# A change to a kernel

A Trainium2 kernel in raw Bass for eight cores. Each change is traced through the code before it is run; then its result is given, and at the end why.

## The inputs

From the reference program:

~~~python
D_MODEL = 1024
BATCH = 8
SEQ = 2048
DEPTH = 1
DEC_BATCH = 128
DEC_SEQ = 4
PAST_LEN = 16384
PAGE_SIZE = 128
N_META = 16
POOL_WIDTH = D_MODEL // 2
POOL_WINDOWS = (2, 4, 8, 16)
POOL_GROUPS = len(POOL_WINDOWS)
POOL_GROUP_DIM = POOL_WIDTH // POOL_GROUPS
POOL_BUF = max(POOL_WINDOWS) - 1
GLA_HEADS = 4
GLA_WIDTH = D_MODEL // 2
GLA_DV = GLA_WIDTH // GLA_HEADS
GLA_DK = GLA_DV // 2
GLA_KW = GLA_HEADS * GLA_DK
GLA_GATE_RANK = 16
GLA_TAU = 16.0
GLA_CHUNK = 64
D_FF = -(-8 * D_MODEL // (3 * 256)) * 256
EPS = 1e-6
_IN_SIZES = (POOL_WIDTH, GLA_KW, GLA_KW, GLA_WIDTH, GLA_WIDTH, GLA_GATE_RANK, D_MODEL, D_MODEL)
IN_DIM = sum(_IN_SIZES)
IN_SPLIT_IDX = tuple(int(s) for s in np.cumsum(_IN_SIZES)[:-1])
kernel_name = 'hybrid_pool_gla_gated_decoder_step'
def setup_inputs(seed: int = 0) -> dict:
    key = jax.random.key(seed)
    ks = jax.random.split(key, 20)
    f32 = jnp.float32
    nrm = lambda k, s, sc: jax.random.normal(k, s, f32) * sc
    return {
        'x_prompt': nrm(ks[0], (BATCH, SEQ, D_MODEL), 1.0),
        'x_sample': nrm(ks[1], (DEC_BATCH, DEC_SEQ, D_MODEL), 1.0),
        'state_pool': nrm(ks[2], (DEPTH, DEC_BATCH, POOL_BUF, POOL_WIDTH), 1.0),
        'state_gla': nrm(ks[3], (DEPTH, DEC_BATCH, GLA_HEADS, GLA_DK, GLA_DV), 1.0),
        'meta_tokens': nrm(ks[4], (N_META, D_MODEL), 1.0),
        'g_mix': 1.0 + nrm(ks[5], (DEPTH, D_MODEL), 0.05),
        'w_in': nrm(ks[6], (DEPTH, D_MODEL, IN_DIM), D_MODEL ** -0.5),
        'w_gk_up': nrm(ks[7], (DEPTH, GLA_GATE_RANK, GLA_KW), GLA_GATE_RANK ** -0.5),
        'b_gk': nrm(ks[8], (DEPTH, GLA_KW), 0.01),
        'w_pool_group': nrm(ks[9], (DEPTH, POOL_GROUPS, POOL_GROUP_DIM, POOL_GROUP_DIM), POOL_GROUP_DIM ** -0.5),
        'pool_scale': 1.0 + nrm(ks[10], (DEPTH, POOL_WIDTH), 0.1),
        'w_pool_proj': nrm(ks[11], (DEPTH, POOL_WIDTH, D_MODEL), POOL_WIDTH ** -0.5),
        'g_gla_norm': 1.0 + nrm(ks[12], (DEPTH, GLA_DV), 0.05),
        'w_gla_proj': nrm(ks[13], (DEPTH, GLA_WIDTH, D_MODEL), GLA_WIDTH ** -0.5),
        'w_out': nrm(ks[14], (DEPTH, D_MODEL, D_MODEL), D_MODEL ** -0.5),
        'g_ffn': 1.0 + nrm(ks[15], (DEPTH, D_MODEL), 0.05),
        'w_ffn_in': nrm(ks[16], (DEPTH, D_MODEL, 2 * D_FF), D_MODEL ** -0.5),
        'w_ffn_out': nrm(ks[17], (DEPTH, D_FF, D_MODEL), D_FF ** -0.5),
        'g_final': 1.0 + nrm(ks[18], (D_MODEL,), 0.05),
    }
~~~

## The kernel

This version passes the check below. Parts that the changes do not touch are left out, as marked.

~~~python
import numpy as np
from contextlib import ExitStack
import concourse.bass as bass
import concourse.mybir as mybir
from concourse.bass_utils import run_bass_kernel_spmd
F32 = mybir.dt.float32
BF16 = mybir.dt.bfloat16
AF = mybir.ActivationFunctionType
ALU = mybir.AluOpType
AX = mybir.AxisListType
D = 1024
NH = 4
DK = 64
DV = 128
DFF = 2816
EPS = 1e-6
SR = 80
NS = 64
PT = 1024
MC = PT + SR
SC = PT
MG = PT + NS
FF_GROUPS = [(0, 6), (6, 8), (14, 8)]
NRING = 4
NX = 3
C_ID = 0
C_MA = 128
C_MAS = 256
C_SEG = 336
C_D0 = 354
C_D0S = 866
C_GN = 946
C_GK = 1074
C_BG = 1202
C_PS = 1204
C_NB = 1208
NCS = 1210
BLK = {'S': (SC, SR), 'T': (SC, NS), 'A': (0, 512), 'B': (512, 512), 'X': (0, 364), 'Y': (364, 364), 'Z': (728, 360)}
UNITS = {0: ['S', 0, 1, 2, 3, 4, 5, 6, 7], 1: [0, 1, 2, 3, 4, 5, 6, 7]}
COLS = {0: ['X', 'Y', 'Z'], 1: ['A', 'B']}
def ucol(u):
    return (SC, SR, 8) if u == 'S' else (u * 128, 128, u)
def mcol(u):
    return (SC, NS, 8) if u == 'S' else (u * 128, 128, u)
def units_in(p, blk):
    c0, n = BLK[blk]
    return [u for u in UNITS[p] if mcol(u)[0] < c0 + n and mcol(u)[0] + mcol(u)[1] > c0]
def blocks_of(p, u):
    return [b for b in COLS[p] if u in units_in(p, b)]
# ... lines 50 to 58 left out
    same = (seg[:, None] == seg[None, :]) & (seg[:, None] >= 0)
# ... lines 60 to 70 left out
def slab_list():
    out = []
    for p in range(2):
        first = [('a', 0), ('a', 3), ('a', 2), ('a', 1), ('ssb', 0), ('a', 5)] if p == 0 else [('a', 3), ('a', 0), ('a', 2), ('a', 1)]
        out += [(p, k, x) for k, x in first + [('a', j) for j in (4, 6, 7, 8, 9, 10, 11)]]
        out += [(p, k, x) for k, x in [('f', 0), ('f', 1), ('f', 2), ('g', 0), ('g', 1)] + [('f', j) for j in range(3, 15)]]
    return out
SLABS = slab_list()
def plan():
# ... lines 80 to 83 left out
    def send():
        while ring['sent'] < min(len(SLABS), ring['limit']):
            j = ring['sent']
            if j >= NRING and j - NRING not in ring['done']:
                break
            add(('slab', j))
            ring['sent'] += 1
    def take(p, kind, x):
        send()
        j = ring['next']
        ring['next'] += 1
        assert SLABS[j] == (p, kind, x) and j < ring['sent'], (SLABS[j], p, kind, x)
        return j
    def drop(j):
        ring['done'].add(j)
        send()
    def stage(freed):
        sg['i'] ^= 1
        before, sg['held'][sg['i']] = sg['held'][sg['i']], freed
        return sg['i'], before
    def put(step):
        add(step)
        if step[0] == 'sB' and step[2] == 'S':
            drop(step[3])
    def spread(dense, side, t0, t1):
        acc, k = 0.0, 0
        for cost in dense:
            acc += cost
            want = max(0, min(len(side), int(len(side) * (acc - t0) / (t1 - t0))))
            while k < want:
                put(side[k])
                k += 1
        while k < len(side):
            put(side[k])
            k += 1
    def gk(p, blk, ci):
        s0 = stage(('scan', p, blk, 0))
        s1 = stage(('scan', p, blk, 1))
        add(('gk', p, blk, ci, s0, s1))
    late_gate = []
    def flush():
        while late_gate:
            add(late_gate.pop(0))
# ... lines 127 to 147 left out
    for p in range(2):
        has_s = p == 0
        units, cols = UNITS[p], COLS[p]
        if has_s:
# ... lines 152 to 232 left out
            jo = take(0, 'a', 2)
            for k, u in enumerate(units):
                add(('og', p, u, jo, stage(('G2', p, u))))
                if k == 0:
                    add(('win', 0, 'B', 2))
        else:
# ... lines 239 to 262 left out
            add(('pbp',))
            jo = take(1, 'a', 2)
            for u in units:
                add(('og', p, u, jo, stage(('G2', p, u))))
        drop(jo)
        jq = take(p, 'a', 1)
        if has_s:
            jss = take(0, 'ssb', 0)
            jp = take(0, 'a', 5)
            for j in range(4):
                add(('qk', 0, 'S', j, jq))
        for j in range(4):
            add(('qk', p, 'A', j, jq))
        add(('rot', 6))
        side = [('sA', p, units[0])]
        nU = len(units)
        for t in range(nU + 2):
            if t + 1 < nU:
                side.append(('sA', p, units[t + 1]))
            if p and 1 <= t <= nU:
                side.append(('sC', p, units[t - 1]))
            if t < nU:
                side.append(('sB', p, units[t]))
                if units[t] == 'S':
                    side[-1] += (jss,)
            if not p and 1 <= t <= nU:
                side.append(('sC', p, units[t - 1]))
            if 1 <= t <= nU:
                side.append(('sD', p, units[t - 1]))
            if t < nU:
                side.append(('sR', p, units[t]))
        held = {}
        def dense():
            if has_s:
                ring['limit'] = ring['sent']
            for j in range(4):
                add(('qk', p, 'B', j, jq))
                yield 1.73
                if has_s:
                    for half in range(2):
                        add(('wp', j, half, jp))
                    yield 0.44
            drop(jq)
            if has_s:
                drop(jp)
            j0 = take(p, 'a', 4)
            if has_s:
                for i, cost in enumerate(gate(p, 'a', 0, j0, None, cols[:1])):
                    if i < 5:
                        add(('winl', i))
                    yield cost
                flush()
                yield from gate(p, 'a', 0, j0, None, cols[1:])
            else:
                yield from gate(p, 'a', 0, j0, None, cols)
            drop(j0)
            j1 = take(p, 'a', 6)
# ... lines 320 to 326 left out
            else:
                yield from gate(p, 'b', 0, held['b0'], held['w'], cols[:1])
                yield from gate(p, 'b', 1, held['b1'], held['w'], cols[:1])
        spread(dense(), side, 2.0, 58.0 if has_s else 61.0)
        add(('rot', 8))
        ring['limit'] = len(SLABS)
# ... lines 333 to 365 left out
        add(('n2t', p, order[-1]))
        side, late = [], []
        if has_s:
            side += [('pf', k) for k in range(NX)]
            for k in range(8):
                side += [('pfs', k), ('pfa', k)]
            side.insert(12, ('smp', 4))
            late.append(('smq', 0))
        else:
            add(('gsp',))
        ticks = {'n': 0}
        def tick():
            ticks['n'] += 1
            if late and ticks['n'] % 2 == 0:
                add(late.pop(0))
            if ticks['n'] % 4 == 0 and side:
                s = side.pop(0)
                add(s)
                if s[0] == 'smp':
                    late.append(('smq', s[1]))
        fslab = 0
        for gi, (f0, nf) in enumerate(FF_GROUPS):
            last = gi == len(FF_GROUPS) - 1
            subs = []
            def ffn(blk, sub, n, js):
                for j in range(n):
                    key = (p, gi, sub + j, blk)
                    s = stage(('act',) + key)
                    if len(js) == 2:
                        add(('fg', key, js[0], j * 128, s))
                        add(('fu', key, js[1], j * 128, s[0]))
                    else:
                        add(('fg', key, js[0], j * 128, s))
                        add(('fu', key, js[0], 256 + j * 128, s[0]))
                    tick()
# ... lines 401 to 447 left out
            for u in order:
                if u == 'S':
                    add(('dS', gi, j0, j1))
                    add(('fs', p, u))
                    add(('ff', p, wait.pop(0)))
                    wait.append(u)
                    continue
                add(('dn', (p, gi, 0, u, 0), 512, j0))
# ... lines 456 to 476 left out
                if wait:
                    add(('ff', p, wait.pop(0)))
                wait.append(u)
            if p == 1:
                add(('fw', order[-1]))
# ... lines 482 to 487 left out
class Events:
    def __init__(self, nc, es, known):
        self.nc, self.es, self.known = nc, es, known
        self.sems, self.n, self.told = {}, {}, {}
    def up(self, sem, *key, by=1):
        if sem not in self.sems:
            self.sems[sem] = self.es.enter_context(self.nc.semaphore(sem))
            self.n[sem] = 0
        self.n[sem] += by
        self.told[key] = (sem, self.n[sem])
        return self.sems[sem], by
    def at(self, *key):
        sem, n = self.known.get(key, ('none', 1)) if self.known is not None else ('none', 1)
        if self.known and sem == 'none':
            raise KeyError(key)
        if sem not in self.sems:
            self.sems[sem] = self.es.enter_context(self.nc.semaphore(sem))
            self.n[sem] = 0
        return self.sems[sem], n
def build_program():
    counted, _ = emit(None)
    return emit(counted)[1]
def emit(known):
# ... lines 511 to 513 left out
    up, at = ev.up, ev.at
    def din(name, shape):
        return nc.dram_tensor(name, list(shape), F32, kind="ExternalInput").ap()
    def dout(name, shape):
        return nc.dram_tensor(name, list(shape), F32, kind="ExternalOutput").ap()
# ... lines 519 to 537 left out
    def sb(name, shape, dt=F32):
        return es.enter_context(nc.sbuf_tensor(name, list(shape), dt))
# ... lines 540 to 550 left out
    ident_b = sb("ident_b", [128, 128], BF16)
# ... lines 552 to 561 left out
    ofb = [sb(f"ofb{i}", [128, 512], BF16) for i in range(3)]
# ... lines 563 to 570 left out
    banks = [es.enter_context(nc.psum_tensor(f"ps{i}", [128, 512], F32)) for i in range(8)]
    def f32v(r, off, n):
        return r[:, off // 2:off // 2 + 2 * n].bitcast(F32)
    def bfv(r, off, n):
        return r[:, off // 2:off // 2 + n]
# ... lines 576 to 593 left out
    ofT = bfv(R4, 8960, 4 * MG).rearrange("p (h n) -> p h n", h=4)
# ... lines 595 to 605 left out
    def w8(j):
        return ring[j % NRING][:, :].rearrange("p (k n) -> p k n", k=8)
    def w4(j):
        return ring[j % NRING][:, :].rearrange("p (k n) -> p k n", k=4)
    def prep_bufs(blk):
        return [x.rearrange("p (c n) -> p c n", c=2) for x in {'S': prepS, 'A': prepA, 'B': prepB}[blk]]
    def cum_of(ci, n):
        return cumb[ci][:, 0:2 * n].rearrange("p (c n) -> p c n", c=2)
    def v_of(u):
        return vS if u == 'S' else vTM[:, u, :]
    def dec_of(p, u):
        return decS[:, :, 16:17] if u == 'S' else dec[p][:, :, u:u + 1]
    def dec_before(p, u):
        return dec_of(0, 7) if (p, u) == (1, 0) else dec_of(p, 'S' if u == 0 else u - 1)
    def unit_before(p, u, n=1):
        i = UNITS[p].index(u) - n
        return (p, UNITS[p][i]) if i >= 0 else ((0, UNITS[0][i]) if p else None)
# ... lines 623 to 625 left out
    def tensor_engine(e):
        held = [None] * 8
        rot = {'n': 8, 'i': 0}
        seen = set()
        def bank(key, freed, b=None):
            if b is None:
                rot['i'] = (rot['i'] + 1) % rot['n']
                b = rot['i']
            if held[b] is not None:
                e.wait_ge(*at(*held[b]))
            held[b] = freed
            bank_of[key] = b
            return banks[b]
        def slab(j, key):
            slab_last[j] = key
            if j not in seen:
                seen.add(j)
                if j > 0:
                    e.wait_ge(*at('slab', j))
        def once(*key):
            if key not in seen:
                seen.add(key)
                return True
            return False
        def feature(key, freed, wk, src, blk, K=8):
            c0, n = BLK[blk]
            out = bank(key, freed)[:, 0:n]
            for k in range(K):
                ins = e.matmul(out, lhsT=wk(k), rhs=src[:, k, c0:c0 + n], start=(k == 0), stop=(k == K - 1))
            return ins
        def token(key, freed, rk, src, u, K=8, n=512):
            c0, r, us = ucol(u) if key[0] == 'v' else mcol(u)
            out = bank(key, freed)[0:r, 0:n]
            for k in range(K):
                ins = e.matmul(out, lhsT=src[:, k, c0:c0 + r], rhs=rk(k), start=(k == 0), stop=(k == K - 1))
            return ins
        def sample(key, freed, r0, r1, src, K, n=512):
            out = bank(key, freed)
            for k in range(K):
                for hf, rk in enumerate((r0, r1)):
                    ins = e.matmul(out[64 * hf:64 * hf + 64, 0:n], lhsT=src[:, k, SC:SC + NS], rhs=rk(k),
                                   start=(k == 0), stop=(k == K - 1))
            return ins
        for s in steps:
# ... lines 670 to 757 left out
            elif what == 'qk':
                p, blk, c, j = s[1:]
                slab(j, ('qk', p, blk, c))
                ins = feature(('qk', p, blk, c), ('qkE', p, blk, c), lambda k: w8(j)[:, k, c * 128:(c + 1) * 128], hT,
                              'T' if blk == 'S' and c < 2 else blk)
                ins.then_inc(*up('qk_mm', 'qk', p, blk, c))
            elif what == 'rot':
                rot['n'] = s[1]
                rot['i'] %= s[1]
            elif what == 'wp':
                g, half, j = s[1:]
                slab(j, ('wp', g, half))
                e.wait_ge(*at('wps'))
                ins = e.matmul(bank(('wp', g, half), ('wpE', g, half))[:, :], lhsT=wg_s[:, g, :],
                               rhs=w4(j)[:, g, half * 512:(half + 1) * 512], start=True, stop=True)
                ins.then_inc(*up('pool_w', 'wp', g, half))
            elif what == 'sA':
# ... lines 775 to 777 left out
                if once('qkE', p, blk):
                    for c in range(4):
                        e.wait_ge(*at('qkE', p, blk, c))
                out = bank(('sc', p, u), ('am', p, u))
                n = mcol(u)[1]
                psv = out[0:n, :].rearrange("p (h n) -> p h n", h=4)
                for c in range(2):
# ... lines 785 to 787 left out
                if u in ('S', 0, 1):
                    pt = bank(('kT', p, u), ('kE', p, u))[:].bitcast(BF16)
                    for c in range(2):
                        ins = e.transpose(out=pt[0:r, c * 128:(c + 1) * 128], in_=keT[:, c, c0:c0 + r], identity=ident_b[:, :])
                    ins.then_inc(*up('k_tr', 'kT', p, u))
            elif what == 'sB':
                p, u = s[1:3]
                c0, r, us = ucol(u)
                i = UNITS[p].index(u)
                kl = kdm[0][0:SR, 0, :] if u == 'S' else keTM[:, u, :]
                if u == 'S':
# ... lines 799 to 804 left out
                e.wait_ge(*at('vE', p, u))
                out = bank(('kv', p, u), ('Sf', p, u))
                for c in range(2) if u != 'S' else ():
                    ins = e.matmul(out[:, c * 256:(c + 1) * 256], lhsT=kl[:, c * 128:(c + 1) * 128],
# ... lines 809 to 814 left out
                if u != 'S':
                    e.wait_ge(*at('Sb', *unit_before(p, u)))
                    bo = bank(('o', p, u), ('ob', p, u), 6 + i % 2)
                    sbo = Sb[(i + 1 - p) % 2]
                    for h in range(4):
                        hv = slice(h * 128, (h + 1) * 128)
                        e.matmul(bo[:, hv], lhsT=attm[i % 2][:, h, :], rhs=vTM[:, us, hv], start=True, stop=False)
                        ins = e.matmul(bo[:, hv], lhsT=qeZ[:, h, c0:c0 + 128], rhs=sbo[:, h // 2, :], start=False, stop=True)
                    ins.then_inc(*up('out_mm', 'o', p, u))
                else:
                    j = s[3]
                    slab(j, ('o', 0, 'S'))
                    sv = ring[j % NRING][:, :].rearrange("p (s c v) -> p s c v", s=16, c=2)
                    p1 = bank(('o', 0, 'S'), ('oTs',))
                    for h in range(4):
                        e.matmul(p1[:, h * NS:(h + 1) * NS], lhsT=vS[0:NS, h * 128:(h + 1) * 128],
                                 rhs=attm[0][0:NS, h, 0:NS], start=(h == 0), stop=False, skip_group_check=True)
                    for s_ in range(16):
                        for c in range(2):
                            o = p1[:, 2 * c * NS:(2 * c + 2) * NS].rearrange("p (e n) -> p e n", e=2)[:, :, 4 * s_:4 + 4 * s_]
                            ins = e.matmul(o, lhsT=sv[:, s_, c, :], rhs=qeZ[:, 2 * c:2 * c + 2, SC + 4 * s_:SC + 4 + 4 * s_],
                                           start=False, stop=(s_ == 15 and c == 1), skip_group_check=True)
                    ins.then_inc(*up('out_mm', 'o', 0, 'S'))
            elif what == 'sR':
                p, u = s[1:]
                if u == 'S':
                    e.wait_ge(*at('oTs'))
                    bo = bank(('oS',), ('ob', 0, 'S'), 6)
                    for h in (0, 2, 1, 3):
                        ins = e.matmul(bo[64 * (h // 2):64 * (h // 2) + 64, (h % 2) * 128:(h % 2 + 1) * 128],
                                       lhsT=sqb[:, h * NS:(h + 1) * NS], rhs=cs[:, C_ID:C_ID + 128], start=True, stop=True)
                    ins.then_inc(*up('out_mm', 'oS'))
            elif what == 'g1':
                key, j = s[1:3]
                p, kind, half, blk, c = key
                slab(j, ('g1',) + key)
                ins = feature(('g1',) + key, ('tanh',) + key, lambda k: w8(j)[:, k, c * 128:(c + 1) * 128], hT, blk)
                ins.then_inc(*up('gate_mm', 'g1', *key))
            elif what == 'g2':
                key, j = s[1:3]
                p, kind, half, blk, c = key
                oc = half * 4 + c
                if kind == 'a':
                    if once('wpE'):
                        e.wait_ge(*at('wpE', 3, 1))
                    for b in {'X': ['A'], 'Y': ['A', 'B'], 'Z': ['B', 'T'], 'A': ['A'], 'B': ['B']}[blk]:
                        if once('pooled', p, b):
                            e.wait_ge(*at('pooled', p, b, 3))
                else:
                    slab(j, ('g2',) + key)
                    for u in units_in(p, blk):
                        if once('ofT', p, u):
                            e.wait_ge(*at('ofT', p, u))
                            if u == 'S':
                                e.wait_ge(*at('ofTS'))
                ins = feature(('g2',) + key, ('mg' if kind == 'a' else 'mgb',) + key,
                              lambda k: (wprime if kind == 'a' else w4(j))[:, k, oc * 128:(oc + 1) * 128],
                              pooled if kind == 'a' else ofT, blk, K=4)
                ins.then_inc(*up('branch_mm', 'g2', *key))
            elif what == 'o':
                p, u, half, j = s[1:]
                slab(j, ('op', p, u, half))
                for blk in blocks_of(p, u):
                    if once('merged', p, blk):
                        e.wait_ge(*at('mg', p, 'b', 0, blk, 3))
                        e.wait_ge(*at('mg', p, 'b', 1, blk, 3))
                ins = token(('op', p, u, half), ('x2', p, u, half), lambda k: w8(j)[:, k, :], merged, u)
                ins.then_inc(*up('outproj_mm', 'op', p, u, half))
            elif what == 'oS':
                j0, j1 = s[1:]
                slab(j0, ('op', 0, 'S'))
                slab(j1, ('op', 0, 'S'))
                ins = sample(('op', 0, 'S'), ('x2', 0, 'S'), lambda k: w8(j0)[:, k, :], lambda k: w8(j1)[:, k, :], merged, 8)
                ins.then_inc(*up('outproj_mm', 'op', 0, 'S'))
            elif what in ('fg', 'fu'):
                key, j, w0, _ = s[1:]
                p, gi, f, blk = key
                slab(j, (what,) + key)
                if what == 'fg' and once('n2t', p, blk):
                    for u in units_in(p, blk):
                        e.wait_ge(*at('n2t', p, u))
                        if u == 'S':
# ... lines 897 to 921 left out
            elif what == 'smp':
                for c in (s[1], s[1] + 1):
                    e.wait_ge(*at('smk', c))
                    out = bank(('smp', c), ('smpA', c))
                    for s2 in range(2):
                        for h in range(4):
# ... lines 928 to 931 left out
    def scalar_engine(e):
        def ps(*key):
            return banks[bank_of[key]]
        def square(dst, src, r, us, *key):
            e.activation(out=dst[0:r, :], in_=src, func=AF.Square, scale=1.0 / 32.0,
                         accum_out=stat[0:r, us * 8:us * 8 + 1]).then_inc(*up('sumsq', 'sq', *key))
        sq_last = {'key': None}
        for s in steps:
            what = s[0]
            if what == 'setup':
                e.wait_ge(*at('negh'))
                e.activation(out=stat[0:1, 7:8], in_=negh[0:1, 0:1], func=AF.Square, scale=1.0, bias=0.0)
                e.wait_ge(*at('gmb'))
                e.activation(out=gmix_bc[:, 512:1024], in_=ps('gmb', 1)[:, :], func=AF.Copy).then_inc(*up('gain_hi', 'gmixhi'))
            elif what == 'n1s':
                i = s[1]
                u = UNITS[0][i]
                c0, r, us = ucol(u)
                e.wait_ge(*at('x', 0, u))
# ... lines 951 to 953 left out
            elif what == 'nT':
                i = s[1]
                u = UNITS[0][i]
                c0, r, us = ucol(u)
                e.wait_ge(*at('nT', i))
                bb = ps('nT', i)[:].bitcast(BF16)
                e.activation(out=hT[:, :, c0:c0 + r], in_=bb.rearrange("p (c n) -> p c n", c=8)[:, :, 0:r],
                             func=AF.Copy).then_inc(*up('norm_out', 'hT', 0, u))
            elif what == 'u':
                p, blk, g = s[1:4]
                e.wait_ge(*at('u', p, blk, g))
                if blk == 'S':
                    e.activation(out=Eb[:, g, 15:31], in_=ps('u', p, blk, g)[:, NS:SR], func=AF.Copy).then_inc(*up('u_out', 'uM', g))
                    if g == 0:
                        e.wait_ge(*at('d_hist'))
                    e.activation(out=xe[g][:, :, 15:19], in_=ps('u', p, blk, g)[:, 0:NS].rearrange("p (s t) -> p s t", s=16),
                                 func=AF.Copy).then_inc(*up('u_out', 'uE', p, blk, g))
                    continue
                e0 = 31 if blk == 'A' else 543
                if p == 1 and blk == 'A':
                    if g == 0:
                        e.wait_ge(*at('n1a', 1, 7))
                        e.wait_ge(*at('exps', 1, 'A'))
                    e.activation(out=Eb[:, g, 16:31], in_=Ehist[:, g, :], func=AF.Copy).then_inc(*up('u_out', 'uH', g))
                e.activation(out=Eb[:, g, e0:e0 + 512], in_=ps('u', p, blk, g)[:, 0:512],
                             func=AF.Copy).then_inc(*up('u_out', 'uE', p, blk, g))
                if blk == 'B':
                    e.wait_ge(*at('uE', p, blk, g))
                    if p == 1:
                        e.wait_ge(*at('uH', g))
                    e.activation(out=Ehist[:, g, :], in_=Eb[:, g, 1040:1055], func=AF.Copy).then_inc(*up('u_out', 'uT', p, g))
            elif what == 'v':
                p, u = s[1:3]
                if p == 1:
                    us = ucol(u)[2]
                    e.wait_ge(*at('v', p, u))
                    e.activation(out=vTM[:, us, :], in_=ps('v', p, u)[:, :], func=AF.Copy).then_inc(*up('v_out_act', 'vE', p, u))
            elif what == 'zr':
                p, blk = s[1:]
# ... lines 993 to 995 left out
                if before:
                    e.wait_ge(*at('gk', *before))
                e.activation(out=zrT[:, 0:n], in_=ps('zr', p, blk)[:, 0:n], func=AF.Copy).then_inc(*up('rank_out', 'zrE', p, blk))
            elif what == 'gk':
                p, blk, ci, *sg = s[1:]
# ... lines 1001 to 1004 left out
                for c in range(2):
                    if sg[c][1]:
                        e.wait_ge(*at(*sg[c][1]))
                    e.activation(out=sgt[sg[c][0]][:, 0:n], in_=ps('gk', p, blk, c)[:, 0:n], func=AF.Exp, scale=-1.0,
                                 bias=cs[:, C_NB + c:C_NB + c + 1]).then_inc(*up('decay_exp', 'gexp', p, blk, c))
                for c in range(2):
                    e.wait_ge(*at('gexp', p, blk, c))
                    e.activation(out=sgt[sg[c][0]][:, 0:n], in_=sgt[sg[c][0]][:, 0:n], func=AF.Ln, scale=1.0,
                                 bias=1.0).then_inc(*up('decay_ln', 'gln', p, blk, c))
            elif what == 'exps':
# ... lines 1015 to 1020 left out
                if (p, blk) == (1, 'A'):
                    e.wait_ge(*at('stored', 6))
                    e.wait_ge(*at('stored', 7))
                e.activation(out=eT, in_=cum_of(ci, n), func=AF.Exp, scale=-1.0 / 16.0).then_inc(*up('decay_e', 'eT', p, blk))
                e.activation(out=eiT, in_=cum_of(ci, n), func=AF.Exp, scale=1.0 / 16.0).then_inc(*up('decay_e', 'exps', p, blk))
            elif what == 'og':
                p, u, j, (si, before) = s[1:]
# ... lines 1028 to 1030 left out
                n = 256 if u == 'S' else 512
                e.activation(out=sgt[si][:, 0:n], in_=ps('og', p, u)[:, 0:n], func=AF.Silu).then_inc(*up('og_out', 'ogE', p, u))
            elif what == 'wp':
                g, half, j = s[1:]
                e.wait_ge(*at('wp', g, half))
                e.activation(out=wprime[:, g, half * 512:(half + 1) * 512], in_=ps('wp', g, half)[:, :],
                             func=AF.Copy).then_inc(*up('pool_wo', 'wpE', g, half))
            elif what == 'sA':
                p, u = s[1:]
                if u in ('S', 0, 1):
                    r = ucol(u)[1]
                    e.wait_ge(*at('kT', p, u))
                    kt = keS if u == 'S' else keTM[:, u, :]
                    e.activation(out=kt[0:r, :], in_=ps('kT', p, u)[:].bitcast(BF16)[0:r, 0:256],
                                 func=AF.Copy).then_inc(*up('k_out', 'kE', p, u))
            elif what == 'sB':
                p, u = s[1:3]
                i = UNITS[p].index(u)
                e.wait_ge(*at('Sf', p, u))
                old = unit_before(p, u, 2)
                if old and old != (0, 'S'):
                    e.wait_ge(*at('o', *unit_before(p, u)))
                for c in range(2):
                    e.activation(out=Sb[(i + p) % 2][:, c, :], in_=Sf[:, c, :], func=AF.Copy,
                                 scale=dec_of(p, u)[:, c, :]).then_inc(*up('state_b', 'Sb', p, u))
                if u == 'S':
                    e.wait_ge(*at('o', 0, 'S'))
                    e.wait_ge(*at('swin', 3))
                    e.activation(out=sqb[:, 0:4 * NS], in_=ps('o', 0, 'S')[:, 0:4 * NS], func=AF.Copy).then_inc(*up('sample_o', 'oTs'))
            elif what == 'sR':
                p, u = s[1:]
                n = 256 if u == 'S' else 512
                before = unit_before(p, u)
                e.wait_ge(*(at('oS') if u == 'S' else at('o', p, u)))
                if before:
                    e.wait_ge(*at('red', *before))
                src = ps('oS') if u == 'S' else ps('o', p, u)
                e.activation(out=sqb[:, 0:n], in_=src[:, 0:n], func=AF.Square, scale=DV ** -0.5).then_inc(*up('head_sq', 'hsq', p, u))
            elif what == 'g1':
                key, j, (si, before) = s[1:]
                n = BLK[key[3]][1]
                e.wait_ge(*at('g1', *key))
                if before:
                    e.wait_ge(*at(*before))
                e.activation(out=sgt[si][:, 0:n], in_=ps('g1', *key)[:, 0:n], func=AF.Tanh, scale=0.5).then_inc(*up('gate_out', 'tanh', *key))
            elif what == 'n2s':
                p, u = s[1:]
                if u == 'S':
                    e.wait_ge(*at('x2', 0, 'S'))
                    square(hbS, xS, 128, 8, 'n2', 0, 'S')
                else:
                    e.wait_ge(*at('x2', p, u, 1))
                    square(hb1[u], xres[:, u, :], 128, u, 'n2', p, u)
            elif what == 'smq':
                for c in (s[1], s[1] + 1):
                    e.wait_ge(*at('smpA', c))
                    for s2 in range(2):
                        for c2 in range(2):
                            x = Sall[:, c * 512 + (s2 * 2 + c2) * 128:c * 512 + (s2 * 2 + c2 + 1) * 128]
                            e.activation(out=x, in_=x, func=AF.Copy,
                                         scale=decS[:, c2, 2 * c + s2:2 * c + s2 + 1]).then_inc(*up('sample_st', 'smpD', c))
            elif what == 'gsp':
                e.wait_ge(*at('red', 1, 7))
                for c in range(2):
                    e.activation(out=sqb[:, c * 128:(c + 1) * 128], in_=Sf[:, c, :], func=AF.Copy,
                                 scale=dec_of(1, 7)[:, c, :]).then_inc(*up('state_last', 'gspE'))
            elif what == 'pfs':
# ... lines 1098 to 1100 left out
            elif what == 'fg':
# ... lines 1102 to 1104 left out
                if before:
                    e.wait_ge(*at(*before))
                e.activation(out=sgt[si][:, 0:n], in_=ps('fg', *key)[:, 0:n], func=AF.Silu).then_inc(*up('silu', 'silu', *key))
            elif what == 'fs':
                p, u = s[1:]
# ... lines 1110 to 1121 left out
            elif what == 'fq':
# ... lines 1123 to 1126 left out
                e.wait_ge(*at(*key))
                e.activation(out=junk[:, c0:c0 + n], in_=xres[:, 7, c0:c0 + n], func=AF.Square, scale=1.0 / 32.0,
                             accum_out=gst[:, 8 * k:8 * k + 1]).then_inc(*up('sumsq', 'fq', k))
            elif what == 'fw':
                yb = xg[:, 640:1024]
                e.wait_ge(*at('last_r'))
                e.wait_ge(*at('xg', 2))
                e.activation(out=yb, in_=yb, func=AF.Copy, scale=stat[:, 16:17]).then_inc(*up('last_y', 'yb'))
    def vector_engine(e):
        def ps(*key):
            return banks[bank_of[key]]
        def sums(p, blk, g, wt, freed):
# ... lines 1139 to 1141 left out
            E = Eb[:, g, e0:e0 + n]
# ... lines 1143 to 1146 left out
            e.tensor_tensor(out=wt[0][:, 0:ln], in0=E[:, 1:n], in1=E[:, 0:ln], op=ALU.add).then_inc(*up('sums', 'sum', p, blk, g, 0))
# ... lines 1148 to 1164 left out
        def scaled(x, dst, g_bc, r, us, *key):
            e.wait_ge(*at('rstd', *key))
            return e.scalar_tensor_tensor(out=dst[0:r, :], in0=x, scalar=stat[0:r, us * 8 + 2:us * 8 + 3], in1=g_bc[0:r, :],
                                          op0=ALU.mult, op1=ALU.mult)
# ... lines 1169 to 1172 left out
        for s in steps:
            what = s[0]
            if what == 'setup':
                e.memset(zrT[0:64, 0:128], 1.0).then_inc(*up('init', 'ones'))
                e.memset(qeZ[:, :, :], 0.0).then_inc(*up('init', 'qz'))
                e.wait_ge(*at('d_id'))
                e.tensor_copy(out=ident_b[:, :], in_=cs[:, C_ID:C_ID + 128]).then_inc(*up('init', 'ident'))
                e.wait_ge(*at('gmb'))
                e.tensor_copy(out=gmix_bc[:, 0:512], in_=ps('gmb', 0)[:, :]).then_inc(*up('init', 'gmixlo'))
# ... lines 1182 to 1218 left out
            elif what == 'decs':
# ... lines 1220 to 1222 left out
                if blk == 'S':
                    e.tensor_copy(out=decS[:, :, 0:16], in_=eT[:, :, 3:NS:4]).then_inc(*up('decay_k', 'decS0'))
                    e.tensor_copy(out=decS[:, :, 16:17], in_=eT[:, :, SR - 1:SR]).then_inc(*up('decay_k', 'dec', 0, 'S'))
                else:
                    k0 = 0 if blk == 'A' else 4
                    e.tensor_copy(out=dec[p][:, :, k0:k0 + 4], in_=eT[:, :, 127:512:128]).then_inc(*up('decay_k', 'dec', p, blk))
            elif what == 'og' and s[1] == 1:
                p, u, j, (si, before) = s[1:]
                e.wait_ge(*at('ogE', p, u))
# ... lines 1232 to 1234 left out
            elif what == 'qk':
# ... lines 1236 to 1239 left out
                pq = ps('qk', p, blk, j)
                if blk == 'S' and j < 2:
                    n = NS
                if j == 0:
                    e.wait_ge(*at('exps', p, blk))
# ... lines 1245 to 1247 left out
                if j < 2:
                    for h in range(2):
                        pr = slice(h * 64, h * 64 + 64)
                        e.scalar_tensor_tensor(out=qeZ[pr, 2 * c + h, c0:c0 + n], in0=pq[pr, 0:n], scalar=DK ** -0.5, in1=eT[pr, c, 0:n],
                                               op0=ALU.mult, op1=ALU.mult).then_inc(*up('qk_out', 'qkE', p, blk, j))
                else:
# ... lines 1254 to 1257 left out
            elif what == 'sA':
                p, u = s[1:]
                c0, r, us = mcol(u)
                i = UNITS[p].index(u)
                mk = cs[0:r, C_MAS:C_MAS + NS] if u == 'S' else cs[0:r, C_MA:C_MA + 128]
                e.wait_ge(*at('sc', p, u))
                if i >= 2:
                    e.wait_ge(*at('o', p, UNITS[p][i - 2]))
                e.tensor_tensor(out=attm[i % 2][0:r, :, 0:r], in0=ps('sc', p, u)[0:r, :].rearrange("p (h n) -> p h n", h=4)[:, :, 0:r],
                                in1=mk.unsqueeze(1).to_broadcast([r, 4, r]), op=ALU.mult).then_inc(*up('att', 'am', p, u))
            elif what == 'sB':
# ... lines 1269 to 1277 left out
                else:
                    e.wait_ge(*at('Sb', *unit_before(p, u)))
                    e.wait_ge(*at('Sf', *unit_before(p, u)))
                    if (p, u) == (1, 0):
                        e.wait_ge(*at('dec', 1, 'A'))
                        e.wait_ge(*at('dec', 1, 'B'))
                    for c in range(2):
                        for h in range(2):
                            pr = slice(h * 64, h * 64 + 64)
                            e.scalar_tensor_tensor(out=Sf[pr, c, :], in0=Sf[pr, c, :], scalar=dec_before(p, u)[pr, c, :],
                                                   in1=pk[pr, c * 256 + h * 128:c * 256 + (h + 1) * 128],
                                                   op0=ALU.mult, op1=ALU.add).then_inc(*up('state', 'Sf', p, u))
            elif what == 'sR':
                p, u = s[1:]
                nh = 2 if u == 'S' else 4
                i = UNITS[p].index(u)
                col = gst[:, (i % 2) * 8:(i % 2) * 8 + nh]
                e.wait_ge(*at('hsq', p, u))
                if unit_before(p, u, 2):
                    e.wait_ge(*at('ob', *unit_before(p, u, 2)))
                e.tensor_reduce(out=col, in_=sqb[:, 0:128 * nh].rearrange("p (h v) -> p h v", h=nh), op=ALU.add,
                                axis=AX.X).then_inc(*up('head_sum', 'red', p, u))
            elif what == 'sC':
                p, u = s[1:]
                us = ucol(u)[2]
                i = UNITS[p].index(u)
                bo = ps('oS') if u == 'S' else ps('o', p, u)
                e.wait_ge(*at('rstd', 'head', p, u))
                e.wait_ge(*at('G2', p, u))
                if unit_before(p, u, 3):
                    e.wait_ge(*at('ofT', *unit_before(p, u, 3)))
                if (p, u) == (0, 2):
                    e.wait_ge(*at('ofTS'))
                for h in range(2 if u == 'S' else 4):
                    hv = slice(h * 128, (h + 1) * 128)
                    e.scalar_tensor_tensor(out=ofb[i % 3][:, hv], in0=bo[:, hv], scalar=gst[:, (i % 2) * 8 + h:(i % 2) * 8 + h + 1],
                                           in1=G2[:, us, hv], op0=ALU.mult, op1=ALU.mult).then_inc(*up('head_out', 'ob', p, u))
            elif what == 'winl':
                if not late:
                    late.append(sums(0, 'B', 3, [gfin_bc[:, 0:544], gffn_bc[:, 0:544]], [('pbs',)]))
                next(late[0], None)
            elif what == 'gm':
                key, si = s[1:]
                p, kind, half, blk, c = key
                c0, n = BLK[blk]
                mg = merged[:, half * 4 + c, c0:c0 + n]
                sg = sgt[si][:, 0:n]
                if (kind, half, blk, c) == ('a', 0, COLS[p][0], 0):
                    e.wait_ge(*at('pooled', p, 'B', 2 if p == 0 else 3))
                if p == 0 and (kind, half, blk, c) == ('a', 0, 'Y', 0):
                    e.wait_ge(*at('pooled', 0, 'B', 3))
                e.wait_ge(*at('tanh', *key))
                e.wait_ge(*at('g2', *key))
                py = ps('g2', *key)[:, 0:n]
                if kind == 'a':
                    e.scalar_tensor_tensor(out=mg, in0=sg, scalar=1.0, in1=py, op0=ALU.add, op1=ALU.mult).then_inc(*up('merge', 'mg', *key))
                else:
                    e.scalar_tensor_tensor(out=sg, in0=sg, scalar=1.0, in1=py, op0=ALU.add, op1=ALU.mult).then_inc(*up('merge', 'mgb', *key))
                    e.wait_ge(*at('mgb', *key))
                    e.tensor_tensor(out=mg, in0=mg, in1=sg, op=ALU.add).then_inc(*up('merge', 'mg', *key))
            elif what == 'o':
                p, u, half, j = s[1:]
                c0, r, us = mcol(u)
                xh = xres[0:r, us, half * 512:(half + 1) * 512]
                e.wait_ge(*at('op', p, u, half))
# ... lines 1343 to 1387 left out
            elif what == 'dn':
                key, n, j = s[1:]
                p, gi, half, u, n0 = key
                c0, r, us = mcol(u)
                xh = xres[0:r, us, half * 512 + n0:half * 512 + n0 + n]
                e.wait_ge(*at(*x_last[u, half]))
# ... lines 1394 to 1442 left out
    def gpsimd_engine(e):
        def power(col, n, r, *key):
            a, b, c = col[0:r, 0:n], col[0:r, n:2 * n], col[0:r, 0:n]
            if n == 1:
                b, c = col[0:r, 1:2], col[0:r, 2:3]
            e.tensor_scalar(out=b, in0=a, scalar1=EPS, scalar2=None, op0=ALU.add).then_inc(*up('eps', 'eps', *key))
            e.wait_ge(*at('eps', *key))
            e.tensor_tensor(out=c, in0=b, in1=negh[0:r, 0:n], op=ALU.pow).then_inc(*up('rstd', 'rstd', *key))
        def sample_power(kind):
            e.wait_ge(*at('other', kind))
            e.tensor_scalar(out=stat[:, 65:66], in0=stat[:, 64:65], scalar1=stat[:, 67:68], scalar2=EPS, op0=ALU.add,
                            op1=ALU.add).then_inc(*up('eps', 'eps', kind, 0, 'S'))
            e.wait_ge(*at('eps', kind, 0, 'S'))
            e.tensor_tensor(out=stat[:, 66:67], in0=stat[:, 65:66], in1=negh[:, 0:1], op=ALU.pow).then_inc(*up('rstd', 'rstd', kind, 0, 'S'))
        for s in steps:
# ... lines 1458 to 1493 left out
            elif what == 'swin':
# ... lines 1495 to 1498 left out
                E = xe[g]
# ... lines 1500 to 1526 left out
            elif what == 'og' and s[1] == 0:
# ... lines 1528 to 1533 left out
                e.tensor_tensor(out=G2[:, us, 0:nh * 128].rearrange("p (h v) -> p h v", h=nh),
                                in0=sgt[si][:, 0:nh * 128].rearrange("p (h v) -> p h v", h=nh),
                                in1=gn_bc.unsqueeze(1).to_broadcast([128, nh, 128]), op=ALU.mult).then_inc(*up('gain2_p', 'G2', p, u))
            elif what == 'sB' and s[2] == 'S':
                e.wait_ge(*at('kE', 0, 'S'))
                e.tensor_scalar(out=kdm[0][0:SR, 0, :], in0=keS[0:SR, :], scalar1=cs[0:SR, C_SEG + 16:C_SEG + 17], scalar2=None,
                                op0=ALU.mult).then_inc(*up('meta_k', 'kl'))
            elif what == 'sR':
                p, u = s[1:]
                i = UNITS[p].index(u)
                e.wait_ge(*at('red', p, u))
                power(gst[:, (i % 2) * 8:(i % 2) * 8 + 8], 2 if u == 'S' else 4, 128, 'head', p, u)
# ... lines 1546 to 1566 left out
    def sync_engine(e):
        turn = {'n': 0, 'held': [None] * 4}
        def transpose(out, in_, *key):
            turn['n'] = (turn['n'] + 1) % 4
            q = turn['n']
            if turn['held'][q]:
                e.wait_ge(*at(*turn['held'][q]))
            turn['held'][q] = key
            e.dma_start(out=out, in_=in_, transpose=True).then_inc(*up(f'd_tr{q}', *key, by=16))
        def exchange(kind):
            e.wait_ge(*at('sq', kind, 0, 'S'))
            if kind == 'fin':
                e.wait_ge(*at('rstd', 'n2', 0, 'S'))
            e.dma_start(out=stat[0:64, 67:68], in_=stat[64:128, 64:65]).then_inc(*up('d_other', 'other', kind, 0, by=16))
            e.dma_start(out=stat[64:128, 67:68], in_=stat[0:64, 64:65]).then_inc(*up('d_other', 'other', kind, by=16))
        def sample_gains(g, i):
            for hf in range(2):
                e.dma_start(out=gS[64 * hf:64 * hf + 64, :],
                            in_=g[64 * hf:64 * hf + 64, 512 * hf:512 * hf + 512]).then_inc(*up('d_gS', 'gS', i, by=16))
        for s in steps:
            what = s[0]
            if what == 'setup':
# ... lines 1589 to 1591 left out
                e.dma_start(out=cs[:, 0:128], in_=cst[:, 0:128]).then_inc(*up('d_id', 'd_id', by=16))
            elif what == 'x' and s[1] == 1:
                u = s[2]
                e.wait_ge(*at('yd', 0, u))
                e.dma_start(out=xres[:, u, :], in_=xp[PT + u * 128:PT + u * 128 + 128, :]).then_inc(*up(f'd_xb{u}', 'x', 1, u, by=16))
            elif what == 'pbs':
                e.wait_ge(*at('uE', 0, 'S', 3))
                for i in range(2):
                    e.dma_start(out=pbs[:, i, :], in_=(gfin_bc, gffn_bc)[i][:, 0:608]).then_inc(*up('d_pbs', 'pbs', by=16))
            elif what == 'pbp':
                e.wait_ge(*at('uT', 1, 3))
                e.dma_start(out=pbp[:, :, :], in_=Ehist[:, :, :]).then_inc(*up('d_pbp', 'pbp', by=16))
            elif what == 'qk':
                p, blk, j = s[1:4]
                c0, n = BLK[blk]
                if blk != 'S' and j >= 2:
                    c = j - 2
                    e.wait_ge(*at('qkE', p, blk, j))
                    if c == 0:
                        e.wait_ge(*at('exps', p, 'B'))
                    if blk == 'A':
                        transpose(keTM[:, 2:4, c * 128:(c + 1) * 128], keT[:, c, 256:512], 'kM', p, blk, c)
                    else:
                        transpose(keTM[:, 4:8, c * 128:(c + 1) * 128], keT[:, c, 512:1024], 'kM', p, blk, c)
            elif what == 'sD':
                p, u = s[1:]
                c0, r, us = mcol(u)
                e.wait_ge(*at('ob', p, u))
                if u == 'S':
                    transpose(ofT[:, 0:2, c0:c0 + r], ofb[0][0:64, 0:256], 'ofT', 0, 'S')
                    transpose(ofT[:, 2:4, c0:c0 + r], ofb[0][64:128, 0:256], 'ofTS')
                else:
                    transpose(ofT[:, :, c0:c0 + r], ofb[UNITS[p].index(u) % 3][:, :], 'ofT', p, u)
            elif what == 'gf':
                e.wait_ge(*at('pbs'))
                e.wait_ge(*at('swin', 3))
                e.wait_ge(*at('pooled', 0, 'B', 3))
                e.dma_start(out=gffn_bc[:, :], in_=g_ffn[:, :]).then_inc(*up('d_gf', 'gf', 0, by=16))
                e.dma_start(out=gfin_bc[:, :], in_=g_fin[:, :]).then_inc(*up('d_gf', 'gf', by=16))
                e.wait_ge(*at('n1a', 0, 0))
                for hf in range(2):
                    e.dma_start(out=xS[64 * hf:64 * hf + 64, :],
                                in_=xm[0:NS, 512 * hf:512 * hf + 512]).then_inc(*up('d_gS', 'xS', by=16))
                sample_gains(g_ffn, 0)
            elif what == 'sin':
                e.wait_ge(*at('g2', 0, 'b', 1, 'Z', 3))
                for i in range(2):
                    e.dma_start(out=Sall[:, i * 2048:(i + 1) * 2048],
                                in_=sgla[:, 8 * i:8 * i + 8].rearrange("p s c v -> p (s c v)")).then_inc(*up(f'd_sin{i}', 'sin', i, by=16))
            elif what == 'n2t':
                p, u = s[1:]
                c0, r, us = mcol(u)
                e.wait_ge(*at('n2a', p, u))
                if u == 'S':
                    transpose(hT[:, 0:4, c0:c0 + r], hbS[0:64, :], 'n2t', 0, 'S')
                    transpose(hT[:, 4:8, c0:c0 + r], hbS[64:128, :], 'n2tS')
                    sample_gains(g_fin, 1)
                else:
                    transpose(hT[:, :, c0:c0 + r], hb1[u], 'n2t', p, u)
            elif what == 'n2s' and s[2] == 'S':
                exchange('n2')
            elif what == 'fs' and s[2] == 'S':
                exchange('fin')
            elif what == 'smq':
                for c in (s[1], s[1] + 1):
# ... lines 1657 to 1659 left out
                    e.dma_start(out=gss[:, 2 * c:2 * c + 2].rearrange("p s c v -> p (s c v)"),
                                in_=Sall[:, c * 512:(c + 1) * 512]).then_inc(*up(f'd_so{c % 2}', 'stored', c, by=16))
            elif what == 'pf' or (what == 'pfa' and s[1] + NX < 8):
                k = s[1] if what == 'pf' else s[1] + NX
                if what == 'pf':
# ... lines 1665 to 1712 left out
_CONSTS = None
def kernel(x_prompt, x_sample, state_pool, state_gla, meta_tokens, g_mix, w_in, w_gk_up, b_gk,
# ... lines 1715 to 1717 left out
    if _CONSTS is None:
        _CONSTS = _build_consts()
# ... lines 1720 to 1723 left out
    def tile_k(w):
        k = w.shape[0] // 128
        return w.reshape(k, 128, w.shape[1]).transpose(1, 0, 2).reshape(128, k * w.shape[1])
# ... lines 1727 to 1770 left out
    R = res.results
# ... lines 1772 to 1781 left out
~~~

## The check

Each version is built for the chip and then run in the instruction-level simulator with its race detector on. The run must end, and the outputs must be finite and agree with the reference within bounds. A version can fail by a data race, a semaphore race, a deadlock, NaN or inf, wrong values, a read of memory that it has not written, or a refusal by the build. The simulator fills memory that was never written with NaN and refuses most reads of bytes that still belong to an earlier tile. The race detector takes semaphore waits and drains, with what follows from them, as order. Queue order serves between TensorE's matmuls and transposes, except in the row-tile case below; on another engine it does not order a compute instruction's write after an earlier compute instruction's read, whatever the distance. It also counts as data races, when nothing orders them, two engines on one PSUM bank and 32-partition quadrant, reads included; two matmuls from different row tiles of one tiling mode into one bank and quadrant; and two Pool instructions in which different Q7 cores both read or both write the same 16 partitions, the cores being counted from each operand's start partition. A wait on an engine's compute instruction covers its earlier compute instructions. Most reads of SBUF or PSUM bytes last written under another tensor's name are refused, padding included.

## Change 1, to the kernel above

~~~diff
--- before.py
+++ after.py
@@ -287,8 +287,10 @@
                     side[-1] += (jss,)
             if not p and 1 <= t <= nU:
                 side.append(('sC', p, units[t - 1]))
-            if 1 <= t <= nU:
+            if p and 1 <= t <= nU:
                 side.append(('sD', p, units[t - 1]))
+            if not p and t >= 2:
+                side.append(('sT', units[t - 2]))
             if t < nU:
                 side.append(('sR', p, units[t]))
         held = {}
@@ -844,6 +846,19 @@
                         ins = e.matmul(bo[64 * (h // 2):64 * (h // 2) + 64, (h % 2) * 128:(h % 2 + 1) * 128],
                                        lhsT=sqb[:, h * NS:(h + 1) * NS], rhs=cs[:, C_ID:C_ID + 128], start=True, stop=True)
                     ins.then_inc(*up('out_mm', 'oS'))
+            elif what == 'sT':
+                u = s[1]
+                c0, r, us = mcol(u)
+                e.wait_ge(*at('ob', 0, u))
+                ob = ofb[UNITS[0].index(u) % 3]
+                bb = bank(('oT', u), ('ofT', 0, u))[:].bitcast(BF16)
+                for h in range(4):
+                    if u == 'S':
+                        pr = slice(64 * (h // 2), 64 * (h // 2) + 64)
+                        ins = e.transpose(out=bb[:, h * NS:(h + 1) * NS], in_=ob[pr, (h % 2) * 128:(h % 2 + 1) * 128], identity=ident_b[pr, pr])
+                    else:
+                        ins = e.transpose(out=bb[:, h * 128:(h + 1) * 128], in_=ob[:, h * 128:(h + 1) * 128], identity=ident_b[:, :])
+                ins.then_inc(*up('out_tr', 'oT', u))
             elif what == 'g1':
                 key, j = s[1:3]
                 p, kind, half, blk, c = key
@@ -865,8 +880,6 @@
                     for u in units_in(p, blk):
                         if once('ofT', p, u):
                             e.wait_ge(*at('ofT', p, u))
-                            if u == 'S':
-                                e.wait_ge(*at('ofTS'))
                 ins = feature(('g2',) + key, ('mg' if kind == 'a' else 'mgb',) + key,
                               lambda k: (wprime if kind == 'a' else w4(j))[:, k, oc * 128:(oc + 1) * 128],
                               pooled if kind == 'a' else ofT, blk, K=4)
@@ -1066,6 +1079,12 @@
                     e.wait_ge(*at('red', *before))
                 src = ps('oS') if u == 'S' else ps('o', p, u)
                 e.activation(out=sqb[:, 0:n], in_=src[:, 0:n], func=AF.Square, scale=DV ** -0.5).then_inc(*up('head_sq', 'hsq', p, u))
+            elif what == 'sT':
+                u = s[1]
+                c0, r, us = mcol(u)
+                e.wait_ge(*at('oT', u))
+                e.activation(out=ofT[:, :, c0:c0 + r], in_=ps('oT', u)[:].bitcast(BF16)[:, 0:4 * r].rearrange("p (h n) -> p h n", h=4),
+                             func=AF.Copy).then_inc(*up('out_t', 'ofT', 0, u))
             elif what == 'g1':
                 key, j, (si, before) = s[1:]
                 n = BLK[key[3]][1]
@@ -1304,10 +1323,10 @@
                 bo = ps('oS') if u == 'S' else ps('o', p, u)
                 e.wait_ge(*at('rstd', 'head', p, u))
                 e.wait_ge(*at('G2', p, u))
-                if unit_before(p, u, 3):
-                    e.wait_ge(*at('ofT', *unit_before(p, u, 3)))
-                if (p, u) == (0, 2):
-                    e.wait_ge(*at('ofTS'))
+                if i >= 3:
+                    e.wait_ge(*(at('oT', UNITS[0][i - 3]) if p == 0 else at('ofT', 1, UNITS[1][i - 3])))
+                elif p == 1:
+                    e.wait_ge(*at('oT', UNITS[0][6 + i]))
                 for h in range(2 if u == 'S' else 4):
                     hv = slice(h * 128, (h + 1) * 128)
                     e.scalar_tensor_tensor(out=ofb[i % 3][:, hv], in0=bo[:, hv], scalar=gst[:, (i % 2) * 8 + h:(i % 2) * 8 + h + 1],
@@ -1617,11 +1636,7 @@
                 p, u = s[1:]
                 c0, r, us = mcol(u)
                 e.wait_ge(*at('ob', p, u))
-                if u == 'S':
-                    transpose(ofT[:, 0:2, c0:c0 + r], ofb[0][0:64, 0:256], 'ofT', 0, 'S')
-                    transpose(ofT[:, 2:4, c0:c0 + r], ofb[0][64:128, 0:256], 'ofTS')
-                else:
-                    transpose(ofT[:, :, c0:c0 + r], ofb[UNITS[p].index(u) % 3][:, :], 'ofT', p, u)
+                transpose(ofT[:, :, c0:c0 + r], ofb[UNITS[p].index(u) % 3][:, :], 'ofT', p, u)
             elif what == 'gf':
                 e.wait_ge(*at('pbs'))
                 e.wait_ge(*at('swin', 3))
~~~

### Trace

1. The hunks in order.
 - Plan: `sD` is kept only for p=1, and `('sT', units[t - 2])` is added for p=0 when t>=2.
 - TensorE gains an `sT` branch: it waits on `ob`, takes one rotating bank under key `('oT', u)`, issues four bf16 transposes from `ofb[i % 3]`, and increments `out_tr`.
 - `g2` loses its wait on `ofTS`.
 - ScalarE gains an `sT` branch: it copies the bank into `ofT[:, :, c0:c0+r]` and increments `out_t` under key `('ofT', 0, u)`.
 - VectorE `sC`: the reuse waits on `ofb` become `oT` for p=0 and for the first three p=1 units, and `ofT` of p=1 after that.
 - Sync `sD`: the S branch, with its two half transposes, is removed.

2. Plan loop. For p=0, nU=9 and t runs 0..10. `sT` is appended for t=2..10, so units[0..8] are S, 0, ..., 7, each once.
 - At t=2 the order is sC(unit 0), sT(S), sR(unit 1).
 - At t=10 only sT(7) is appended.
 - sC of a unit is appended at t=i+1 and its sT at t=i+2, so the `ob` that sT waits on comes from an earlier step. The trip counts are right.

3. Does the `ofb` rotation still guard reuse?
 - p=0: i=3 (unit 2) writes `ofb[0]` and waits on `oT` of UNITS[0][0]='S', whose transposes read `ofb[0]`. i=8 (unit 7) writes `ofb[2]` and waits on `oT` of UNITS[0][5]=4, also slot 2.
 - p=1: i=0,1,2 wait on `oT` of UNITS[0][6], [7], [8], that is units 5, 6, 7 in slots 0, 1, 2. i=3 waits on p=1 unit 0's DMA, slot 0.
 - Every wait names the last reader of its slot. The increment sits on the fourth transpose, and a wait on an engine's compute instruction covers its earlier compute instructions. Reuse is ordered.

4. Can the new bank use deadlock? `rot` is 6 here, so `bank` gives 0..5; banks 6 and 7 hold `o` and `oS`.
 - The bank taken by `oT` is freed by `('ofT', 0, u)`, which ScalarE's own sT step raises after waiting on `oT`.
 - ScalarE needs nothing later from TensorE for that step.
 - VectorE's sC(i) waits on `oT` of i-3, whose sT is appended before sC(i): for i=3, sT(S) at t=2 and sC(unit 2) at t=4.
 - No cycle is visible in the printed steps. The interleaved dense steps are partly left out.

5. Ordinary units. `ob[:, h*128:(h+1)*128]` is [128,128] bf16, the output is `bb[:, h*128:(h+1)*128]`, and the identity is `ident_b[:, :]`.
 - The bank viewed as bf16 holds 1024 columns per partition, and 512 are written.
 - The bf16 output matches the input dtype, as the Trainium skill requires of a PE transpose. Runs of 128 from an even start are whole words, so each element lands at its own address.
 - All four use K=128, one full row tile, so queue order serves. ScalarE reads the bank after `oT`, all 128 partitions and 4*128 columns, every byte written.

6. Unit S values. sR fills `oS` with heads 0 and 1 on partitions 0..63 and heads 2 and 3 on 64..127, and sC writes `ofb[0]` in that layout.
 - h=0: pr=0:64, in_=ob[0:64, 0:128], out=bb[:, 0:64].
 - h=1: pr=0:64, in_=ob[0:64, 128:256], out=bb[:, 64:128].
 - h=2: pr=64:128, in_=ob[64:128, 0:128], out=bb[:, 128:192].
 - h=3: pr=64:128, in_=ob[64:128, 128:256], out=bb[:, 192:256].
 - `ident_b[64:128, 64:128]` is an identity block, so the shapes are [64,128] by [64,64] giving [128,64]. ScalarE then reads 4*64=256 columns as h=4 by n=64. The arithmetic and the indices are right.

7. Is queue order enough among those four? A transpose is a matmul with the data as stationary operand, and the row position follows from where the SBUF operands start.
 - h=0 and h=1 contract over partitions 0..63, so K=64 at row position 0. h=2 and h=3 contract over 64..127, so K=64 at row position 64. These are two row tiles of one mode, 64 rows by 128 columns.
 - All four write output partitions 0..127, hence all four quadrants, of the single bank taken by `bank(('oT', u), ...)`.
 - Per the Trainium skill, different row tiles may not access one PSUM bank at the same time, and keeping them apart is left to software. Disjoint columns do not help, since the hazard is per bank and quadrant.
 - Between h=1 and h=2 the loop has no wait: the only `then_inc` follows the loop, and the only waits precede it.
 - The check names exactly this as a race: two matmuls from different row tiles of one tiling mode into one bank and quadrant. Queue order is excepted across row tiles.

8. Do the existing S paths share this shape? `sR` for S writes `bo[64*(h//2):...]` with `lhsT=sqb[:, ...]`: K is 128, so only the column tiles differ, over disjoint partitions. `sample` likewise uses K=128 with two column halves. The `o` S matmuls contract over `vS[0:NS]` (K=64 at row 0) and then K=128, so no second row position of one mode appears. The new branch is the first printed place that places K=64 at partition 64 in a bank shared with partition 0.

9. The removed `ofTS` waits. One ScalarE copy now writes all four heads of S, so `g2`'s wait on `('ofT', 0, 'S')` covers both halves. In sC the `ofTS` wait guarded the second DMA's read of `ofb[0]`, and `oT` of S replaces it. Left-out lines could name `ofTS` elsewhere, but nothing printed does.

10. Weighing. Plan, slot reuse, layout and bank release hold. The transposes h=1 and h=2 of unit S come from row tiles 0 and 64 into one bank and the same quadrants with nothing ordering them, on every schedule, because the program order is fixed. The forecast is a reported data race on PSUM at `sT` of unit S.

Verdict before the run: it fails with a data race (chance of passing: 6 in 100).

### Result

The version failed with a data race.

~~~text
PsumBankConflict: PSUM bank conflict (core 0): PE WRITE(ps2) and the earlier PE WRITE(ps2) both use PSUM bank 2, partitions 0-31, and nothing orders them: the earlier instruction is PE instruction #625 and engine PE is only synchronized with PE instructions through #589. PSUM collision: two Tensor Engine matmuls from different row tiles (stationary operands at SBUF partitions 0 and 64, tiling mode 64x128) write the same PSUM bank quadrant (partitions 0-127 and 0-127) without ordering. The PE array runs different row tiles of one tiling mode concurrently; on trn2 this is NRT error 1004 (PSUM_COLLISION) at 4 or more fp32 columns per matmul and silently wrong sums at 1-2 columns.
Prior Instruction I-821 :  PE Matmult out=[dt.bfloat16@ps2_set+64:[[1024, 128], [1, 64]]] in=[dt.bfloat16@ident_b_set:[[128, 64], [1, 64]], dt.bfloat16@ofb0_set+128:[[512, 64], [1, 128]]] start_tensor_calc=True stop_tensor_calc=True is_transpose=True tile_size=(64, 128) tile_position=(0, 0) 
Current Instruction I-822 :  PE Matmult out=[dt.bfloat16@ps2_set+128:[[1024, 128], [1, 64]]] in=[dt.bfloat16@ident_b_set+8256:[[128, 64], [1, 64]], dt.bfloat16@ofb0_set+32768:[[512, 64], [1, 128]]] start_tensor_calc=True stop_tensor_calc=True is_transpose=True tile_size=(64, 128) tile_position=(64, 0) 
~~~

## Trying a fix

Step 7 found this fault. I-821 is h=1 at tile_position (0, 0), I-822 is h=2 at (64, 0); both write ps2 in 64x128 mode, and PE is synchronized only through #589, before #625. A repair must make h=2 wait for h=1's completion; `sT` is the only printed place.

~~~diff
--- before.py
+++ after.py
@@ -856,5 +856,9 @@
                     if u == 'S':
                         pr = slice(64 * (h // 2), 64 * (h // 2) + 64)
+                        if h == 2:
+                            e.wait_ge(*at('oTh'))
                         ins = e.transpose(out=bb[:, h * NS:(h + 1) * NS], in_=ob[pr, (h % 2) * 128:(h % 2 + 1) * 128], identity=ident_b[pr, pr])
+                        if h == 1:
+                            ins.then_inc(*up('out_tr', 'oTh'))
                     else:
                         ins = e.transpose(out=bb[:, h * 128:(h + 1) * 128], in_=ob[:, h * 128:(h + 1) * 128], identity=ident_b[:, :])
~~~

The increment on h=1 covers h=0 too, and h=2 and h=3 follow the wait, so the two row tiles are ordered. `out_tr` gains one count, which `up` records before that of `oT` for S, so later targets shift with it, and the wait needs only an already issued transpose. The remaining risk is a second fault behind the first, likely in left-out users of `R4` or of `ofTS`; the printed orderings speak against one. Chance of passing: 85 in 100.

The patched version passed the check.

The run confirms that the wait on `oTh` ends the report, with no second fault behind it; the patched version was not run on a chip. The patch cures the fault: h=0 and h=1 have completed before h=2 and h=3 start. The wait is not the only possible repair, as the text before the run had it: giving each row tile a PSUM bank of its own would also remove the shared bank. It gives up only the overlap of the two row tiles in unit S, which one shared bank forbids anyway. The forecast's remark on left-out users of `R4` and `ofTS` was a guess.

## Why change 1 failed

The deciding rule, stated by the message and by the Trainium skill, is that different row tiles of one tiling mode may not write one PSUM bank and quadrant at the same time. Queue order does not count across different row tiles of one tiling mode in one bank and quadrant, and disjoint columns do not help. The skill reports measured collisions for such writes, so a chip would be harmed too. The starting kernel turned unit S by two DMA transposes into `ofT`, outside PSUM, so the rule did not apply to these lines.

The trace in hindsight. The forecast before change 1 was right, and step 7 decided it: it named the two row positions, the shared bank and the missing wait. Step 4 is loose in one point: `p1 = bank(('o', 0, 'S'), ('oTs',))` gives the `o` of unit S a rotating bank, so banks 6 and 7 hold only `oS` and the `o` of the ordinary units. Step 4 left the interleaved dense steps open. The pass of the patched version, which keeps the plan order, the `ofb` waits and the bank release, shows no deadlock or reuse fault there in the simulator. Steps 4 and 9 leaned on left-out lines, and both said so.

To carry over. When transposes or matmuls read different partition ranges of their inputs, work out the row tile of each piece from its start partition, and check that pieces from different row tiles of one tiling mode do not write one PSUM bank and quadrant without a wait or an explicit drain between them, even at disjoint columns.
